# A change to a kernel

A Trainium2 kernel in raw Bass. Each change is traced through the code before it is run; then its result is given, and at the end why.

## The inputs

From the reference program:

~~~python
D_MODEL = 1024
BATCH = 1
SEQ = 512
DEPTH = 1
GRID_W = 64
CTX_LEN = 256
N_HEADS = 8
N_KV_HEADS = 2
HEAD_DIM = 64
GQA_GROUP = N_HEADS // N_KV_HEADS
ATT_WIDTH = N_HEADS * HEAD_DIM
KV_WIDTH = N_KV_HEADS * HEAD_DIM
CONV_WIDTH = D_MODEL - ATT_WIDTH
CONV_GROUPS = 8
CONV_K = 3
WINDOW = 128
BLOCK = 128
ROPE_THETA = 10000.0
N_EXPERTS = 16
EC_CAPACITY_FACTOR = 2
D_EXPERT = 1024
EPS = 1e-6
IN_WIDTH = ATT_WIDTH + 2 * KV_WIDTH + 3 * CONV_WIDTH
SPLIT_POINTS = [ATT_WIDTH, ATT_WIDTH + KV_WIDTH, ATT_WIDTH + 2 * KV_WIDTH,
                ATT_WIDTH + 2 * KV_WIDTH + CONV_WIDTH, ATT_WIDTH + 2 * KV_WIDTH + 2 * CONV_WIDTH]
DEPTH_2 = 2
N_MIXERS = 2
N_POOL_LAYERS = (DEPTH_2 + 1) // 2
N_MLA_LAYERS = DEPTH_2 // 2
POOL_WINDOWS = (2, 4, 8, 16)
N_POOL_GROUPS = len(POOL_WINDOWS)
POOL_GROUP = D_MODEL // N_POOL_GROUPS
N_HEADS_2 = D_MODEL // 128
QK_NOPE = 128
QK_ROPE = 64
QK_HEAD = QK_NOPE + QK_ROPE
V_HEAD = 128
Q_LORA = 3 * D_MODEL // 4
Q_BLOCK = 128
def setup_inputs(seed=0):
    out = dict(first_inputs(seed))
    for name, value in second_inputs(seed + 1).items():
        if name != "x":
            out[name + "_2"] = value
    return out
def setup_inputs(seed=0):
    import zlib
    import numpy as np
    out = dict(_drawn_inputs(seed))
    spreads = {}
    factors = {'ctx': 3.254,
     'b_ada': 4.1,
     'sink': 8.0,
     'g_ffn': 2.806,
     'mla_q_norm_2': 8.0,
     'mla_kv_norm_2': 7.184,
     'mla_q_head_norm_2': 8.0,
     'mla_k_head_norm_2': 8.0}
    for name, (base, spread) in spreads.items():
        noise = np.random.default_rng([zlib.crc32(name.encode()), seed]).standard_normal(out[name].shape)
        drawn = base * np.exp(spread * noise) if base else spread * noise
        out[name] = __import__('jax').numpy.asarray(drawn.astype(out[name].dtype))
    for name, factor in factors.items():
        out[name] = (out[name] * factor).astype(out[name].dtype)
    return out
~~~

## The kernel

This version passes the check below. Parts that the changes do not touch are left out, as marked.

~~~python
from contextlib import ExitStack
import numpy as np
import concourse.bass as bass
from concourse import mybir
F32 = mybir.dt.float32
F32R = mybir.dt.float32r
I32 = mybir.dt.int32
ALU = mybir.AluOpType
ACT = mybir.ActivationFunctionType
AX_X = mybir.AxisListType.X
P = 128
T = 512
C = 256
D = 1024
KD = D // P
# ... lines 16 to 33 left out
COL, NCOLS = {}, 0
for _n, _k in _names:
    COL[_n] = (NCOLS, _k)
# ... lines 37 to 48 left out
    first, rest, before, low = [], [], [], []
# ... lines 50 to 71 left out
    one, two = np.zeros((P, 15), np.float32), np.zeros((P, 14), np.float32)
# ... lines 73 to 96 left out
def build(nc, A, out):
    st = ExitStack()
    with st:
        def sem(name):
            return st.enter_context(nc.semaphore(name))
        base = 16512
        def place(name, shape, dt, at):
            return nc.alloc_sbuf_tensor_at(name, shape, dt, offset=base + at)
        def up(n):
            return (n + 31) // 32 * 32
        KB = 1024
        TILE = T * 4
        X0, HH, HL, G = 0, 16 * KB, 32 * KB, 48 * KB
# ... lines 110 to 113 left out
        CO = TM + 11 * TILE
        x = place("x", [P, KD, T], F32, X0)
        hH = place("hH", [P, KD, T], F32R, HH)
        hL = place("hL", [P, KD, T], F32R, HL)
# ... lines 118 to 127 left out
        cols = place("cols", [P, NCOLS], F32, CO)
# ... lines 129 to 132 left out
        mod = place("mod", [P, 64], F32, c2 + 544)
        gain1 = place("gain1", [P, 3 * KD], F32, c2 + 544 + 256)
        stat = place("stat", [P, 64], F32, c2 + 544 + 256 + 96)
        qstat = place("qstat", [P, 64], F32, c2 + 1152)
        assert base + c2 + 1152 + 256 <= 229368, base + c2 + 1408
        ctx = place("ctx", [P, KD, C], F32, G)
        cH = place("cH", [P, KD, C], F32R, G + 8 * KB)
        cL = place("cL", [P, KD, C], F32R, G + 16 * KB)
        PT = place("PT", [P, 2, 5, T], F32, G)
# ... lines 142 to 148 stand in the diff
        window_first = place("window_first", [P, C + 2 * P], F32, G + 54 * KB)
        vT = place("vT", [P, T + C], F32, G + 67 * KB)
        V = place("V", [P, 6, P], F32, G + 70 * KB)
        conv = place("conv", [P, 4, T], F32, G + 73 * KB)
        rope = place("rope", [P, 2, T], F32, G + 81 * KB)
        window = place("window", [P, C + 3 * P], F32, G + 85 * KB)
        catH, catL = hH, hL
        ring = place("ring", [P, 2 * RING, 1024], F32, G + 24 * KB)
        xt = place("xt", [P, NB, D], F32, G)
# ... lines 158 to 160 left out
        xs = place("xs", [P, D], F32, G + 16 * KB)
# ... lines 162 to 182 left out
        tokH = place("tokH", [P, NB, D], F32R, G)
        tokL = place("tokL", [P, NB, D], F32R, G + 16 * KB)
# ... lines 185 to 203 left out
        V2 = place("V2", [P, NB, D], F32, HL)
# ... lines 205 to 211 left out
        pb = [pair[i // 2][:, 512 * (i % 2):512 * (i % 2) + 512] for i in range(8)]
        def col(name, k=0):
            return cols[:, COL[name][0] + k:COL[name][0] + k + 1]
        def tab(name, n=None):
            a, k = TAB[name]
            return tabs[:, a:a + (n or k)]
        cols_loaded = sem("cols_loaded")
        small_loaded, x_loaded, ctx_loaded = sem("small_loaded"), sem("x_loaded"), sem("ctx_loaded")
# ... lines 220 to 226 stand in the diff
        out_taken = sem("out_taken")
        sq_done, ssq_done, norm_summed = sem("sq_done"), sem("ssq_done"), sem("norm_summed")
        std_done, rstd_done = sem("std_done"), sem("rstd_done")
        x_normed, rstd_both = sem("x_normed"), sem("rstd_both")
        h_raw, h_hi, h_lo = sem("h_raw"), sem("h_hi"), sem("h_lo")
        gate_ready, g_raw = sem("gate_ready"), sem("g_raw")
        silu_done, g_hi, g_lo = sem("silu_done"), sem("g_hi"), sem("g_lo")
# ... lines 234 to 239 left out
        kz_cleared, kz_ready, window_loaded = sem("kz_cleared"), sem("kz_ready"), sem("window_loaded")
# ... lines 241 to 286 left out
        NX, NCTX, NH2, NFIN, N1A, NMA, N2A, N1B, NMB, NKL, NQL, N2B = range(12)
        KT = [KD] * 9 + [KKV, KQ, KD]
# ... lines 289 to 292 left out
        IS_SPLIT = [q not in (NH2, N1A) for q in range(12)]
# ... lines 294 to 296 left out
        LO0 = [sum(k for r, k in enumerate(KT[:q]) if IS_SPLIT[r]) for q in range(12)]
# ... lines 298 to 304 left out
        def bank(tile):
            return 2 * (tile % 2)
# ... lines 307 to 324 left out
        def shifted(n, it, by=4):
# ... lines 326 to 334 left out
        rstd_of[NCTX] = sg[:, 0, :]
# ... lines 336 to 343 left out
        def _(sp):
            sp.dma_start(cols[:, :], A["cols"]).then_inc(cols_loaded, 16)
            def ada(a):
                if 4 <= a < 20:
                    sp.wait_ge(ada_used, a - 3)
                elif a >= 20:
                    sp.wait_ge(ada_added, a - 19)
                k, b = (a // 2, a % 2) if a < 16 else (a % 8, a // 8)
                sp.dma_start(adaw[:, a % 4, :], A["w_ada"][k * P:k * P + P, b * 1024:b * 1024 + 1024])\
                  .then_inc(ada_landed[a % 4], 16)
            def strip(n, src, it=None):
                if n >= STAGE:
                    sp.wait_ge(strip_lo, shifted(n - STAGE + 1, it))
                sp.dma_start(stage[:, n % STAGE, 0:width[n]], src).then_inc(strip_landed[n % STAGE], 16)
# ... lines 358 to 362 left out
            def ffn(n0, f, start=0):
                down = A["down"][f]
                with sp.Fori(start, KF // 2) as i:
                    ffn_tiles(n0, f, i)
                d0 = n0 + 2 * KF
                with sp.Fori(0, KD // 2) as i:
                    for j in range(4):
                        strip(d0 + j, down[i * 4 + j], i)
            for a in range(16):
                ada(a)
# ... lines 373 to 388 stand in the diff
                    strip(W_IN + n, A["w_in"][n])
                if n < 16:
                    ada(16 + 2 * n)
                    ada(17 + 2 * n)
            for n in range(8):
                strip(W_OUT + n, A["w_out"][n])
            def experts(d, it):
                w = 2 * (d % RING)
                sp.dma_start(ring[:, w:w + 2, :], A["experts"][it, d].rearrange("p (e f) -> p e f", e=2)).then_inc(exp_landed[d % RING], 16)
            sp.wait_ge(pv_done, NB)
            sp.wait_ge(pt_act, 32)
            sp.wait_ge(att_lo, NB)
            sp.wait_ge(cat_lo, 4)
            for d in range(8):
                experts(d, 0)
            sp.wait_ge(strip_lo, FFN1A)
            sp.wait_ge(strip_used, FFN1A)
            for d in range(8, RING):
                experts(d, 0)
            with sp.Fori(0, PAIRS - 1) as i:
                for d in range(24):
                    sp.wait_ge(exp_used, i * 24 + (d + 1))
                    experts((d + RING) % 24, i + (d + RING) // 24)
            for d in range(8):
                sp.wait_ge(exp_used, LAST + d + 1)
                experts(d + RING, PAIRS - 1)
            for d in range(4):
                sp.wait_ge(exp_used, LAST + RING + d + 1)
                sp.dma_start(ring[:, 2 * d:2 * d + 2, :], A["experts"][PAIRS - 1, 20 + d].rearrange("p (e f) -> p e f", e=2)).then_inc(exp_landed[d], 16)
# ... lines 418 to 421 left out
            sp.wait_ge(strip_used, POOL)
            sp.dma_start(band_raw[:, :], A["tabs"][:, NTAB:NTAB + NBAND]).then_inc(band_loaded, 16)
            ffn(FFN2A, 1)
            ffn(FFN1B, 2)
            for n in range(9):
                strip(M_IN + n, A["mla_in"][LAT_ORDER[n]])
                if n == 4:
                    sp.wait_ge(strip_used, M_IN)
                    sp.dma_start(posi[:, :], A["positions"]).then_inc(pos_loaded, 16)
                    sp.dma_start(select[:, :, :], A["select"].rearrange("h (k p) -> h k p", p=P)).then_inc(select_loaded, 16)
# ... lines 432 to 437 left out
            sp.wait_ge(h_lo, LO0[N2B])
            sp.dma_start(cmask[:, :], A["causal"]).then_inc(mask_loaded, 16)
            for n in range(8):
                strip(M_OUT + n, A["mla_out"][n])
            ffn(FFN2B, 3)
            for m in range(KD):
                sp.wait_ge(out_taken, T_FFN2B + KF + m + 1)
                sp.dma_start(out[:, m * T:(m + 1) * T], x[:, m, :]).then_inc(out_stored, 16)
            sp.wait_ge(out_stored, 16 * KD)
        @block.gpsimd
# ... lines 448 to 454 stand in the diff
            pool.tensor_copy(band[:, :], band_raw[:, :]).then_inc(band_ready, 1)
            pool.wait_ge(h_lo, LO0[N2B])
            pool.wait_ge(sq_done, SQ0[N2B])
            pool.memset(kr[:, :, :], 0.0).then_inc(kr_cleared, 1)
        @block.scalar
        def _(act):
            def hi(n, it=None):
                if n >= N_STRIPS:
                    return
                landed = 16 * (n // STAGE + 1)
                act.wait_ge(strip_landed[n % STAGE], shifted(landed, it, 16))
                if FFN1A <= n < FFN1A + 2:
                    act.wait_ge(exp_used, LAST + 18)
                elif FFN1A + 2 <= n < FFN1A + 4 and it is None:
                    act.wait_ge(strip_used, FFN1A)
                elif n >= 2:
                    act.wait_ge(strip_used, shifted(n - 1, it))
                act.activation(halves(n)[0], stage[:, n % STAGE, 0:width[n]], ACT.Copy).then_inc(strip_hi, 1)
# ... lines 473 to 476 left out
            def root(q, features, at=6):
                act.wait_ge(norm_summed, q + 1)
                act.wait_ge(ones_set, 2)
                if q:
                    act.wait_ge(rstd_done, q)
                act.activation(std[:, 0:WID[q]], pb[at][:, 0:WID[q]], ACT.Sqrt, bias=eps[:, 0:1], scale=1.0 / features)\
                   .then_inc(std_done, 1)
            def norm_hi(q, dst, shift=None):
                for k in range(KT[q]):
                    act.wait_ge(h_raw, RAW0[q] + k + 1)
                    src = hraw[:, (RAW0[q] + k) % 2, 0:WID[q]]
                    if shift is None:
                        ins = act.activation(dst[:, k, :], src, ACT.Copy)
                    else:
                        ins = act.activation(dst[:, k, :], src, ACT.Identity, bias=mod[:, shift + k:shift + k + 1])
                    ins.then_inc(h_hi, 1)
            def prepare(q, k, src, gain, it=None):
# ... lines 494 to 496 left out
                a = COL[gain][0]
                scale = cols[:, a + k:a + k + 1] if it is None else cols[:, bass.ds(it * 2 + (a + k), 1)]
                dst = (nH if q == NQL else hH)[:, g, :]
                act.activation(dst, src[:, g, :], ACT.Copy, scale=scale).then_inc(h_hi, 1)
            def ffn(n0, t0, f, q):
                def inner(tile, it):
# ... lines 503 to 506 left out
                    act.activation(dst, gf[:, tile % 2, :], ACT.Copy).then_inc(g_hi, 1)
                def tiles(e, it):
                    hi(n0 + e + 2, it)
                    hi(n0 + e + 3, it)
                    inner(e // 2, it)
                    hi(n0 + e + 4, it)
                    hi(n0 + e + 5, it)
                    inner(e // 2 + 1, it)
                if f:
                    hi(n0 + 2)
                    hi(n0 + 3)
                    root(q, D)
                    hi(n0 + 4)
                inner(0, None)
                hi(n0 + 5)
# ... lines 522 to 534 left out
                def down(e, it):
                    hi(d0 + e + 2, it)
                    hi(d0 + e + 3, it)
                    if q1 < 12:
                        added(e // 2, it)
                    hi(d0 + e + 4, it)
                    hi(d0 + e + 5, it)
                    if q1 < 12:
                        added(e // 2 + 1, it)
                with act.Fori(0, KD // 2 - 1) as i:
                    down(0, i)
                down(2 * KD - 4, None)
            act.wait_ge(cols_loaded, 16)
            act.activation(stat[:, 0:16], cols[:, 0:16], ACT.Silu).then_inc(cond_ready, 1)
# ... lines 549 to 564 stand in the diff
            norm_hi(NCTX, cH, shift=48)
            for s in range(18):
                hi(s + 2)
            act.wait_ge(strip_used, 18)
            for k in range(4):
                act.wait_ge(out_taken, 9 + 3 * k)
                act.activation(catH[:, 4 + k, :], conv[:, k, :], ACT.Copy).then_inc(cat_hi, 1)
            def att_exp(u):
                lo_, hi_ = keys(UNITS[u][0])
                act.wait_ge(bias_ready, u + 1)
                p = prob[:, u % 4, 0:C + hi_ - lo_ + 1]
                act.activation(p, p, ACT.Exp, bias=stat[:, 16 + u % 4:17 + u % 4], scale=SCALE1,
                               accum_out=stat[:, 20 + u % 4:21 + u % 4]).then_inc(exp_done, 1)
            def att_turned(u):
# ... lines 579 to 582 left out
                if len(kv_tiles[n]) == 5:
                    act.activation(PT[:, j, 4, a * P:(a + 1) * P], pb[5][:, 0:P], ACT.Copy).then_inc(pt_fifth, 1)
                act.activation(PT[:, j, 0:4, a * P:(a + 1) * P],
                               pb[4 + 2 * (u % 2)][:, :].rearrange("p (k q) -> p k q", k=4), ACT.Copy).then_inc(pt_act, 1)
            def att_out(n):
                act.wait_ge(pv_done, n + 1)
                act.activation(catH[:, 0:4, n * P:(n + 1) * P], pb[7][:, :].rearrange("p (k q) -> p k q", k=4), ACT.Copy)\
# ... lines 590 to 597 left out
            def residual_squares(n0, t0, q, gain=None):
                for s in range(KD):
                    if n0 + s + 2 != FFN1A and n0 + s + 1 != FFN1A:
                        hi(n0 + s + 2)
# ... lines 602 to 619 left out
            act.activation(stat[:, 16:20], pb[7][:, 0:NB], ACT.Sqrt, bias=eps[:, 0:1], scale=1.0 / D).then_inc(std_done, 1)
# ... lines 621 to 626 left out
            def tokens_out(it, p):
                act.wait_ge(gathered, count(it, p, 2, 1))
                act.activation(xs[:, 0:512], pb[6][:, :], ACT.Copy).then_inc(xs_act, 1)
            def tokens_turned(it, p):
                act.wait_ge(xs_turned, count(it, p, 2, 1))
                for k in range(4):
                    ins = act.activation(xsT[:, k, :], pb[2][:, k * P:(k + 1) * P], ACT.Identity, bias=mod[:, 24 + k:25 + k],
                                         scale=gain1[:, 16 + k:17 + k])
                ins.then_inc(xsT_act, 1)
# ... lines 636 to 639 left out
            def hidden_turned(it, p):
                act.wait_ge(hid_turned, count(it, p, 2, 1))
                act.activation(hidT[:, 0:4, :], pb[0][:, :].rearrange("p (k s) -> p k s", k=4), ACT.Copy).then_inc(hidT_act, 1)
            def expert_out(it, p):
                act.wait_ge(exp_used, count(it, p, 24, 24))
                act.activation(xs[:, 0:512], pb[4][:, :], ACT.Copy).then_inc(y_act, 1)
                act.wait_ge(pg_turned, count(it, p, 1, 1))
                act.activation(pickgT[:, :], pb[6][:, :], ACT.Copy).then_inc(pgT_ready, 1)
# ... lines 648 to 662 left out
            for k in range(KD):
                act.wait_ge(x_added, (PAIRS - 1) * KD + k + 1)
                act.activation(hH[:, k, :], x[:, k, :], ACT.Copy, scale=both_gains[:, k:k + 1]).then_inc(h_hi, 1)
# ... lines 666 to 673 left out
            act.activation(stat[:, 0:4], pb[7][:, 0:NB], ACT.Sqrt, bias=eps[:, 0:1], scale=1.0 / D).then_inc(std_done, 1)
            act.wait_ge(both_step, 2)
            act.activation(stat[:, 12:16], stat[:, 8:12], ACT.Sqrt, bias=eps[:, 0:1], scale=1.0 / D).then_inc(std_done, 1)
# ... lines 677 to 680 left out
            act.activation(stat[:, 0:NB], pb[7][:, 0:NB], ACT.Sqrt, bias=eps[:, 0:1], scale=1.0 / D).then_inc(std_done, 1)
            def token_hi(half):
                act.wait_ge(strip_used, POOL + 2 * half + 2)
# ... lines 684 to 720 left out
            def key_out(h):
# ... lines 722 to 724 left out
                else:
                    act.wait_ge(strip_used, M_K + g + 1)
                head_square(1 + h, pb[K_BANKS[g][m]][:, :])
                act.activation(kn[:, h, :], pb[K_BANKS[g][m]][:, :], ACT.Copy).then_inc(keyed, 1)
            def value_out(r):
# ... lines 730 to 732 left out
                else:
                    act.wait_ge(strip_used, M_V + g + 1)
                act.activation(V2[:, i, 512 * g:512 * g + 512], pb[V_BANKS[i]][:, :], ACT.Copy).then_inc(valued, 1)
            def qsum_out(group):
                act.wait_ge(hq_summed, (15, 21)[group])
                act.activation(qsum[group][:, :], pb[4 + group][0:4, :], ACT.Copy).then_inc(qsum_copied, 1)
# ... lines 739 to 778 left out
            def turn_out(u):
# ... lines 780 to 783 left out
                act.activation(pT2[h % 2][:, 0:b + 1, b * P:(b + 1) * P],
                               pb[2 + u % 2][:, 0:(b + 1) * P].rearrange("p (k q) -> p k q", q=P), ACT.Copy).then_inc(pt_act, 1)
            def head_out(h):
                act.wait_ge(pv_done, NB + h + 1)
                act.activation(oH[:, h, :], pb[4 + h % 2][:, :], ACT.Copy).then_inc(att_hi, 1)
            for u in range(MH * NB + LAG + 2):
                if u < MH * NB:
                    soft(u)
                if u == 2:
                    hi(M_OUT + 1)
# ... lines 794 to 800 left out
        def _(pe):
            def three(ps, lhs, rhs, first, last):
                (lh, ll), (rh, rl) = lhs, rhs
                pe.matmul(ps, lh, rh, start=first, stop=False)
                pe.matmul(ps, lh, rl, start=False, stop=False)
                return pe.matmul(ps, ll, rh, start=False, stop=last)
            def weights(n, c, w=P):
                high, low = halves(n)
                return high[:, c:c + w], low[:, c:c + w]
            def norm_sum(q, at=6):
# ... lines 811 to 813 left out
                else:
                    pe.wait_ge(ones_set, 2)
                pe.matmul(pb[at][:, 0:WID[q]], ones[:, :], ssq[:, 0:WID[q]], start=True, stop=True).then_inc(norm_summed, 1)
            def whole(n, tile, kt, high, low, lows_of=None, heads_of=None):
                pe.wait_ge(strip_lo, n + 1)
                pe.wait_ge(out_taken, tile - 1)
                for k in range(kt):
                    if lows_of is not None:
                        pe.wait_ge(h_lo, lows_of + k + 1)
                    if heads_of is not None:
                        pe.wait_ge(att_lo, heads_of + k + 1)
                    mm = three(pb[bank(tile)][:, :], weights(n, k * P), (high[:, k, :], low[:, k, :]), k == 0, k == kt - 1)
                mm.then_inc(strip_used, 1)
            def mod_sum(b):
                pe.wait_ge(ada_added, 8 * (b - 1))
                pe.wait_ge(mod_ready, b)
                for m in range(KD):
                    mm = pe.matmul(pb[7][:, 8 * b + m:8 * b + m + 1], acc[:, b % 2, m * P:(m + 1) * P], ones[:, 0:1], start=True, stop=True)
                mm.then_inc(mod_summed, 1)
            pe.wait_ge(cond_ready, 1)
# ... lines 834 to 865 stand in the diff
                    pe.wait_ge(out_taken, s)
                    if r >= 2:
                        pe.wait_ge(rope_done, r - 1)
                    pe.matmul(pb[4 + r % 2][:, :], tab("turn"), src, start=True, stop=True).then_inc(turned, 1)
                if s in (4, 8, 12, 16):
                    mod_sum(1 + s // 4)
                if s == 9:
                    pe.wait_ge(rope_done, 5)
                    for i in range(6):
                        mm = pe.transpose(pb[4 + i // 4][:, (i % 4) * P:(i % 4 + 1) * P], vT[:, i * P:(i + 1) * P], tab("ident"))
                        if i in (3, 5):
                            mm.then_inc(v_turned, 1)
            def att_scores(u):
# ... lines 879 to 887 left out
                pe.matmul(pb[2 * j][:, 0:C], q, kZ[:, j, T:T + C], start=True, stop=True)
                mm = pe.matmul(pb[2 * j][:, C:2 * C], q, kZ[:, j, lo_:lo_ + C], start=True, stop=True)
                if hi_ - lo_ > C:
                    mm = pe.matmul(pb[2 * j + 1][:, 0:hi_ - lo_ - C], q, kZ[:, j, lo_ + C:hi_], start=True, stop=True)
                mm.then_inc(scored, 1)
            def att_turn(u):
# ... lines 894 to 897 left out
                for k in range(tiles):
# ... lines 899 to 902 left out
                    mm = pe.transpose(dst, prob[:, u % 4, k * P:(k + 1) * P], tab("ident"))
                mm.then_inc(p_turned, 1)
            def att_values(n):
                pe.wait_ge(pt_act, 8 * n + 8)
                pe.wait_ge(v_ready, 2)
                if n == 0:
                    pe.wait_ge(mod_ready, 6)
# ... lines 910 to 917 left out
            def mixed_out(s, features):
                pe.wait_ge(strip_lo, W_OUT + s + 1)
# ... lines 920 to 951 left out
            for s in range(2):
                mixed_out(s, range(4)).then_inc(strip_used, 1)
# ... lines 954 to 1057 left out
            pe.wait_ge(strip_lo, FFN1A + 2)
            for k in range(KD):
                pe.wait_ge(h_lo, LO0[NFIN] + k + 1)
                for part in range(2):
                    mm = three(pb[bank(T_FFN1A) + part][:, :], weights(FFN1A + part, k * P), (hH[:, k, :], hL[:, k, :]), k == 0, k == KD - 1)
                    if k == KD - 1:
                        mm.then_inc(strip_used, 1)
# ... lines 1065 to 1081 left out
            def ffn(n0, t0, f, q):
                lows = LO0[q]
                def inner(tile, it, waits):
                    for part in range(2):
# ... lines 1086 to 1088 left out
                        pe.wait_ge(strip_lo, shifted(n + 1, it))
                        if part == 0:
                            pe.wait_ge(out_taken, T_POOL + 5 if f == 1 and waits else shifted(t0 + tile - 1, it, 2))
                        for k in range(KD):
                            if waits and part == 0:
                                pe.wait_ge(h_lo, lows + k + 1)
                            mm = three(pb[bank(t0 + tile) + part][:, :], weights(n, k * P), (hH[:, k, :], hL[:, k, :]), k == 0, k == KD - 1)
                        mm.then_inc(strip_used, 1)
                def outer(m, it):
                    t = t0 + KF + m
                    for half in range(2):
                        n = n0 + 2 * KF + 2 * m + half
                        pe.wait_ge(strip_lo, shifted(n + 1, it))
# ... lines 1102 to 1107 left out
                        mm.then_inc(strip_used, 1)
# ... lines 1109 to 1121 left out
            def token_product(g):
# ... lines 1123 to 1136 left out
                mm.then_inc(strip_used, 1)
# ... lines 1138 to 1177 left out
            def turn(r, src):
# ... lines 1179 to 1186 left out
                pe.matmul(pb[7 - r % 2][:, :], tab("turn"), src, start=True, stop=True).then_inc(turned, 1)
# ... lines 1188 to 1210 left out
            def keys_of(g, m):
                n = M_K + g
                if m == 0:
                    pe.wait_ge(strip_lo, n + 1)
# ... lines 1215 to 1222 left out
                for k in range(KKV):
                    if g == m == 0:
                        pe.wait_ge(h_lo, LO0[NKL] + k + 1)
                    mm = three(pb[K_BANKS[g][m]][:, :], weights(n, (2 * m + k) * P), (nH[:, KQ + k, :], nL[:, KQ + k, :]), k == 0, k == KKV - 1)
                mm.then_inc(k_made if m < 3 else strip_used, 1)
            def queries(s):
                n = M_Q + s
                pe.wait_ge(strip_lo, n + 1)
# ... lines 1231 to 1237 left out
                for k in range(KQ):
                    if s == 0:
                        pe.wait_ge(h_lo, LO0[NQL] + k + 1)
                    mm = three(pb[bank(T_MQ + s)][:, :], weights(n, k * P), (nH[:, k, :], nL[:, k, :]), k == 0, k == KQ - 1)
                mm.then_inc(strip_used, 1)
            def values_of(g, i):
                n = M_V + g
                r = NB * g + i
                if i == 0:
                    pe.wait_ge(strip_lo, n + 1)
# ... lines 1248 to 1254 left out
                mm.then_inc(v_made if i < 3 else strip_used, 1)
# ... lines 1256 to 1335 left out
        def _(dve):
            def lo(n, it=None):
# ... lines 1338 to 1342 left out
                dve.tensor_tensor(low, stage[:, n % STAGE, 0:w], high, ALU.subtract).then_inc(strip_lo, 1)
            def clear(q):
                if q:
                    dve.wait_ge(norm_summed, q)
                dve.memset(ssq[:, :], 0.0).then_inc(ssq_done, 1)
            def add(q, k, it=None, src=None):
                dve.wait_ge(sq_done, shifted(SQ0[q] + k + 1, it, 2))
                dve.wait_ge(ssq_done, shifted(SS0[q] + k + 1, it, 2))
                w = WID[q]
                dve.tensor_tensor(ssq[:, 0:w], ssq[:, 0:w], sq[:, (SQ0[q] + k) % 2, 0:w] if src is None else src, ALU.add).then_inc(ssq_done, 1)
# ... lines 1353 to 1355 left out
            def norm_low(q, src, gain, high, low, shift=None):
                w = WID[q]
                dve.wait_ge(rstd_done, q + 1)
                for k in range(KT[q] + 1):
                    if k < KT[q]:
                        if q or k >= 2:
                            dve.wait_ge(h_hi, HI0[q] + max(k - 1, 0))
                            dve.wait_ge(h_lo, LO0[q] + (max(k - 1, 0) if low is not None else 0))
                        dve.scalar_tensor_tensor(out=hraw[:, (RAW0[q] + k) % 2, 0:w], in0=src[:, k, :], scalar=gain(k),
                                                 in1=rstd_of[q][:, 0:w], op0=ALU.mult, op1=ALU.mult).then_inc(h_raw, 1)
                    if k and low is not None:
                        dve.wait_ge(h_hi, HI0[q] + k)
                        raw = hraw[:, (RAW0[q] + k - 1) % 2, 0:w]
                        if shift is None:
                            ins = dve.tensor_tensor(low[:, k - 1, :], raw, high[:, k - 1, :], ALU.subtract)
                        else:
                            ins = dve.scalar_tensor_tensor(out=low[:, k - 1, :], in0=raw, scalar=mod[:, shift + k - 1:shift + k],
                                                           in1=high[:, k - 1, :], op0=ALU.add, op1=ALU.subtract)
                        ins.then_inc(h_lo, 1)
            def lowered(q, k, src, gain, it=None):
                g = k if it is None else it * 2 + k
                a = COL[gain][0]
                scale = cols[:, a + k:a + k + 1] if it is None else cols[:, bass.ds(it * 2 + (a + k), 1)]
                high, low = (nH, nL) if q == NQL else (hH, hL)
                dve.wait_ge(h_hi, shifted(HI0[q] + k + 1, it, 2))
                dve.scalar_tensor_tensor(out=low[:, g, :], in0=src[:, g, :], scalar=scale, in1=high[:, g, :],
                                         op0=ALU.mult, op1=ALU.subtract).then_inc(h_lo, 1)
            def ada(a):
# ... lines 1384 to 1390 stand in the diff
                    dve.tensor_scalar(acc[:, b % 2, :], w, v, None, ALU.mult).then_inc(ada_added, 1)
                else:
                    dve.wait_ge(ada_added, a - 16)
# ... lines 1394 to 1400 stand in the diff
                dve.wait_ge(mod_ready, need)
                dve.scalar_tensor_tensor(out=gain1[:, dst:dst + 8], in0=mod[:, scale_col:scale_col + 8], scalar=1.0,
                                         in1=cols[:, COL[g][0]:COL[g][0] + 8], op0=ALU.add, op1=ALU.mult).then_inc(gain_ready, 1)
            dve.wait_ge(cols_loaded, 16)
# ... lines 1405 to 1422 stand in the diff
            norm_low(NX, x, lambda k: gain1[:, k:k + 1], hH, hL, shift=0)
            invert(NCTX)
            norm_low(NCTX, ctx, lambda k: gain1[:, 8 + k:9 + k], cH, cL, shift=48)
            def rope_finish(dst, rot, sine, cosine, tmp, r0):
                dve.wait_ge(turned, r0 + 1)
                if r0:
                    dve.wait_ge(rope_done, r0)
# ... lines 1430 to 1432 left out
                if r0 == 0:
                    dve.tensor_tensor(kZ[0:64, 0, 0:T], dst[0:64, :], tmp[0:64, :], ALU.add).then_inc(kz_ready, 1)
                    dve.tensor_tensor(kZ[64:128, 1, 0:T], dst[64:128, :], tmp[64:128, :], ALU.add).then_inc(rope_done, 1)
                else:
                    dve.tensor_tensor(dst, dst, tmp, ALU.add).then_inc(rope_done, 1)
            for s in range(18):
# ... lines 1439 to 1442 left out
                dve.wait_ge(strip_used, s + 1)
                ps = pb[bank(s)][:, :]
                if s < 2:
                    dst = (kT, vT)[s]
                    dve.tensor_copy(dst[:, 0:T], ps)
                    if s == 0:
                        dve.wait_ge(kz_cleared, 2)
                        dve.tensor_copy(kZ[0:64, 0, T:T + C], pb[bank(s) + 1][0:64, 0:C])
                        dve.tensor_copy(kZ[64:128, 1, T:T + C], pb[bank(s) + 1][64:128, 0:C]).then_inc(out_taken, 1)
                    else:
                        dve.tensor_copy(vT[:, T:T + C], pb[bank(s) + 1][:, 0:C]).then_inc(out_taken, 1)
                elif s < 6:
                    dve.tensor_copy(qT[:, s - 2, :], ps).then_inc(out_taken, 1)
                else:
                    i, part = divmod(s - 6, 3)
                    w3 = [cols[:, COL["conv_w"][0] + 3 * i + j:COL["conv_w"][0] + 3 * i + j + 1] for j in range(3)]
# ... lines 1459 to 1461 left out
                    elif part == 1:
# ... lines 1463 to 1467 left out
                        dve.scalar_tensor_tensor(out=y[:, 1:T], in0=u[:, 0:T - 1], scalar=w3[0], in1=y[:, 1:T],
                                                 op0=ALU.mult, op1=ALU.add).then_inc(conv_part, 1)
                        dve.wait_ge(conv_part, 3 * i + 2)
                        dve.scalar_tensor_tensor(out=y[:, 0:T - 1], in0=u[:, 1:T], scalar=w3[2], in1=y[:, 0:T - 1],
                                                 op0=ALU.mult, op1=ALU.add).then_inc(conv_part, 1)
# ... lines 1473 to 1481 left out
                if s == 11:
                    dve.wait_ge(v_turned, 2)
                    dve.tensor_copy(V[:, 0:4, :], pb[4][:, :].rearrange("p (k d) -> p k d", k=4)).then_inc(v_ready, 1)
                    dve.tensor_copy(V[:, 4:6, :], pb[5][:, 0:C].rearrange("p (k d) -> p k d", k=2)).then_inc(v_ready, 1)
# ... lines 1486 to 1490 left out
            def att_soft(u):
# ... lines 1492 to 1505 left out
                dve.tensor_tensor_reduce(prob[:, u % 4, 0:w], pair[j][:, 0:w], (window if n else window_first)[:, 0:w], 1.0, -3e38,
                                         ALU.add, ALU.max, m2).then_inc(masked, 1)
# ... lines 1508 to 1532 left out
            def residual(n0, t0, q, gain, after=None):
                clear(q)
                for s in range(KD):
                    if n0 + s + 2 != FFN1A and n0 + s + 1 != FFN1A:
                        lo(n0 + s + 2)
                    dve.wait_ge(strip_used, n0 + s + 1)
# ... lines 1539 to 1551 left out
            dve.tensor_tensor(wr_shift[:, :, :], wr[:, :, :], mod[:, 24:32].unsqueeze(2).broadcast_to([P, KD, E]), ALU.mult).then_inc(wr_scaled, 1)
            clear(NH2)
            for s in range(KD):
                if W_OUT + s + 2 < FFN1A:
                    lo(W_OUT + s + 2)
                dve.wait_ge(strip_used, W_OUT + s + 1)
                dve.scalar_tensor_tensor(out=x[:, s, :], in0=pb[bank(T_OUT + s)][:, :], scalar=mod[:, 16 + s:17 + s], in1=x[:, s, :],
                                         op0=ALU.mult, op1=ALU.add).then_inc(out_taken, 1)
# ... lines 1560 to 1569 left out
            for i in range(NB):
                dve.scalar_tensor_tensor(out=af[:, i, :], in0=pb[5][:, i * E:(i + 1) * E], scalar=stat[:, 20 + i:21 + i], in1=shift_row[:, :],
                                         op0=ALU.mult, op1=ALU.add).then_inc(logits_done, 1)
# ... lines 1573 to 1591 left out
            dve.tensor_tensor_scan(scan[:, :], work[:, 1, :], work[:, 1, :], 0.0, ALU.add, ALU.max).then_inc(top_step, 1)
# ... lines 1593 to 1599 left out
            dve.tensor_tensor(both_gains, cols[:, COL["g_final"][0]:COL["g_final"][0] + KD],
                              cols[:, COL["ffn1a"][0]:COL["ffn1a"][0] + KD], ALU.mult).then_inc(gain_ready, 1)
            def picks(it, p, weighted):
                for k in range(NB):
                    for j in range(2):
                        e = slice(2 * p + j, 2 * p + j + 1) if it is None else bass.ds(it * 2 + (2 * p + j), 1)
                        o = (pickg if weighted else pick)[:, k, 64 * j:64 * j + 64]
                        if weighted:
                            ins = dve.tensor_scalar(o, tab("slot"), posT[:, k, e], af[:, k, e], ALU.is_equal, ALU.mult)
                        else:
                            ins = dve.tensor_scalar(o, tab("slot"), posT[:, k, e], stat[:, 20 + k:21 + k], ALU.is_equal, ALU.mult)
                ins.then_inc(pickg_ready if weighted else pick_ready, 1)
# ... lines 1612 to 1614 left out
            def tokens_turned(it, p):
                dve.wait_ge(xs_turned, count(it, p, 2, 2))
                for k in range(4):
                    ins = dve.tensor_scalar(xsT[:, 4 + k, :], pb[3][:, k * P:(k + 1) * P], gain1[:, 20 + k:21 + k], mod[:, 28 + k:29 + k],
                                            ALU.mult, ALU.add)
                ins.then_inc(xsT_dve, 1)
# ... lines 1621 to 1628 left out
            def expert_out(it, p):
                dve.wait_ge(exp_used, count(it, p, 24, 24))
                dve.tensor_copy(xs[:, 512:1024], pb[5][:, :]).then_inc(y_dve, 1)
                for k in range(KD):
                    dve.wait_ge(scattered, count(it, p, KD, k + 1))
                    dve.scalar_tensor_tensor(out=x[:, k, :], in0=pb[7 - k % 2][:, :], scalar=mod[:, 40 + k:41 + k], in1=x[:, k, :],
                                             op0=ALU.mult, op1=ALU.add).then_inc(x_added, 1)
# ... lines 1636 to 1656 left out
            def both(k):
                dve.wait_ge(h_hi, HI0[NFIN] + k + 1)
                dve.scalar_tensor_tensor(out=hL[:, k, :], in0=x[:, k, :], scalar=both_gains[:, k:k + 1], in1=hH[:, k, :],
                                         op0=ALU.mult, op1=ALU.subtract).then_inc(h_lo, 1)
# ... lines 1661 to 1691 left out
                    dve.tensor_scalar(sq[:, r, i * P:(i + 1) * P], tab("ident"), column[:, i:i + 1], None, ALU.mult).then_inc(both_step, 1)
# ... lines 1693 to 1852 left out
            def mean_squares(group):
# ... lines 1854 to 1861 left out
                for b in range(NB):
                    ins = dve.tensor_scalar(qstat[:, 8 + 4 * b:12 + 4 * b], pb[4 + group][:, 4 * b:4 * b + 4], qstat[:, 4 + b:5 + b], None, ALU.mult)
# ... lines 1864 to 2018 left out
~~~

## The check

Each version is built for the chip and then run in the instruction-level simulator with its race detector on. The run must end, and the outputs must be finite and agree with the reference within bounds. A version can fail by a data race, a semaphore race, a deadlock, NaN or inf, wrong values, a read of memory that it has not written, or a refusal by the build. The simulator fills memory that was never written with NaN and refuses most reads of bytes that still belong to an earlier tile.

## Change 1, to the kernel above

~~~diff
--- before.py
+++ after.py
@@ -142,7 +142,6 @@
         adaw = place("adaw", [P, 4, 1024], F32, G + 24 * KB)
         prob = place("prob", [P, 4, 648], F32, G + 24 * KB)
         acc = place("acc", [P, 2, 1024], F32, G + 40 * KB)
-        mod_row = place("mod_row", [2, 2048], F32, G + 48 * KB)
         qT = place("qT", [P, 4, T], F32, G + 56 * KB)
         kT = place("kT", [P, T], F32, G + 64 * KB)
         kZ = place("kZ", [P, 2, T + C], F32, G + 48 * KB)
@@ -220,7 +219,6 @@
         ones_set = sem("ones_set")
         ada_landed = [sem(f"ada_landed{i}") for i in range(4)]
         cond_ready, ada_used, ada_added = sem("cond_ready"), sem("ada_used"), sem("ada_added")
-        mod_rowed = sem("mod_rowed")
         mod_summed, mod_ready, gain_ready = sem("mod_summed"), sem("mod_ready"), sem("gain_ready")
         strip_landed = [sem(f"strip_landed{i}") for i in range(STAGE)]
         strip_hi, strip_lo, strip_used = sem("strip_hi"), sem("strip_lo"), sem("strip_used")
@@ -373,16 +371,15 @@
                 if a == 3:
                     sp.dma_start(x[:, :, :], A["x"].rearrange("p (k t) -> p k t", k=KD)).then_inc(x_loaded, 16)
                     sp.dma_start(tabs[:, :], A["tabs"][:, 0:NTAB]).then_inc(small_loaded, 16)
-                if a == 7:
+                if a == 9:
                     strip(W_IN, A["w_in"][0])
                     strip(W_IN + 1, A["w_in"][1])
-                if a == 9:
+                if a == 11:
                     sp.dma_start(ctx[:, :, :], A["ctx"].rearrange("p (k t) -> p k t", k=KD)).then_inc(ctx_loaded, 16)
             sp.dma_start(rope[:, :, :], A["rope"].rearrange("p (k t) -> p k t", k=2)).then_inc(small_loaded, 16)
             sp.dma_start(wr[:, :, :], A["w_router"].rearrange("p (k e) -> p k e", k=KD)).then_inc(wr_loaded, 16)
             for n in range(18):
                 if n == 6:
-                    sp.wait_ge(mod_summed, 2)
                     sp.dma_start(window[:, :], A["window"][:, 0:C + 3 * P]).then_inc(window_loaded, 16)
                     sp.dma_start(window_first[:, :], A["window"][:, C + 3 * P:2 * C + 5 * P]).then_inc(window_loaded, 16)
                 if n >= 2:
@@ -448,7 +445,7 @@
         def _(pool):
             pool.memset(ones[:, :], 1.0).then_inc(ones_set, 1)
             pool.memset(eps[:, :], EPS).then_inc(ones_set, 1)
-            pool.wait_ge(mod_summed, 2)
+            pool.wait_ge(ones_set, 2)
             pool.memset(kZ[64:128, 0, :], 0.0).then_inc(kz_cleared, 1)
             pool.memset(kZ[0:64, 1, :], 0.0).then_inc(kz_cleared, 1)
             pool.wait_ge(band_loaded, 16)
@@ -549,16 +546,12 @@
             act.wait_ge(x_loaded, 16)
             for k in range(KD):
                 square(NX, k, x[:, k, :])
+            root(NX, D)
+            hi(0)
+            hi(1)
             act.wait_ge(ctx_loaded, 16)
             for k in range(KD):
                 square(NCTX, k, ctx[:, k, :])
-            root(NX, D)
-            hi(0)
-            hi(1)
-            act.wait_ge(small_loaded, 32)
-            for half in range(4):
-                act.wait_ge(ada_used, 15 + half // 2)
-                act.activation(mod_row[:, half * 512:(half + 1) * 512], pb[half][0:2, :], ACT.Copy).then_inc(mod_rowed, 1)
             root(NCTX, D)
             act.wait_ge(mod_ready, 2)
             norm_hi(NX, hH, shift=0)
@@ -834,32 +827,31 @@
             for a in range(16):
                 k, b = a // 2, a % 2
                 pe.wait_ge(ada_landed[a % 4], 16 * (a // 4 + 1))
-                for half in range(2):
-                    mm = pe.matmul(pb[2 * b + half][0:2, :], stat[:, k:k + 9:8], adaw[:, a % 4, half * 512:(half + 1) * 512],
-                                   start=(k == 0), stop=(k == KD - 1))
+                for m in range(KD):
+                    mm = pe.matmul(pb[b][:, 2 * m:2 * m + 2], adaw[:, a % 4, m * P:(m + 1) * P], stat[:, k:k + 9:8],
+                                   start=(k == m == 0), stop=(k == m == KD - 1))
                 mm.then_inc(ada_used, 1)
-                if a == 11:
+                if a == 9:
                     norm_sum(NX)
             norm_sum(NCTX)
-            for m in range(2 * KD):
-                if m % 4 == 0:
-                    pe.wait_ge(mod_rowed, m // 4 + 1)
-                mm = pe.transpose(pb[7][:, 2 * m:2 * m + 2], mod_row[:, m * P:(m + 1) * P], tab("ident", 2)[0:2, :])
-            mm.then_inc(mod_summed, 2)
+            pe.wait_ge(strip_lo, 2)
+            for k in range(KD):
+                pe.wait_ge(h_lo, LO0[NX] + k + 1)
+                for s in range(2):
+                    three(pb[bank(s)][:, :], weights(s, k * P), (hH[:, k, :], hL[:, k, :]), k == 0, k == KD - 1)
+            for k in range(KD):
+                pe.wait_ge(h_lo, LO0[NCTX] + k + 1)
+                for s in range(2):
+                    mm = three(pb[bank(s) + 1][:, 0:C], weights(s, k * P), (cH[:, k, :], cL[:, k, :]), k == 0, k == KD - 1)
+                    if k == KD - 1:
+                        mm.then_inc(strip_used, 1)
             for s in range(18):
-                pe.wait_ge(strip_lo, s + 1)
                 if s >= 2:
+                    pe.wait_ge(strip_lo, s + 1)
                     pe.wait_ge(out_taken, s - 1)
-                for k in range(KD):
-                    if s == 0:
-                        pe.wait_ge(h_lo, LO0[NX] + k + 1)
-                    mm = three(pb[bank(s)][:, :], weights(s, k * P), (hH[:, k, :], hL[:, k, :]), k == 0, k == KD - 1)
-                if s < 2:
                     for k in range(KD):
-                        if s == 0:
-                            pe.wait_ge(h_lo, LO0[NCTX] + k + 1)
-                        mm = three(pb[bank(s) + 1][:, 0:C], weights(s, k * P), (cH[:, k, :], cL[:, k, :]), k == 0, k == KD - 1)
-                mm.then_inc(strip_used, 1)
+                        mm = three(pb[bank(s)][:, :], weights(s, k * P), (hH[:, k, :], hL[:, k, :]), k == 0, k == KD - 1)
+                    mm.then_inc(strip_used, 1)
                 if s in ROT_AT:
                     r = ROT_AT[s]
                     src = kT[:, 0:T] if r == 0 else qT[:, r - 1, :]
@@ -1384,7 +1376,7 @@
                 b, k = divmod(a, KD)
                 dve.wait_ge(ada_landed[a % 4], 16 * (a // 4 + 1))
                 if k == 0 and b >= 4:
-                    dve.wait_ge(mod_summed, b - 1)
+                    dve.wait_ge(mod_summed, b - 3)
                 w, v = adaw[:, a % 4, :], stat[:, k:k + 1]
                 if k == 0:
                     dve.wait_ge(cond_ready, 1)
@@ -1394,7 +1386,7 @@
                     dve.scalar_tensor_tensor(out=acc[:, b % 2, :], in0=w, scalar=v, in1=acc[:, b % 2, :],
                                              op0=ALU.mult, op1=ALU.add).then_inc(ada_added, 1)
             def mod_take(b):
-                dve.wait_ge(mod_summed, b + 1)
+                dve.wait_ge(mod_summed, b - 1)
                 bias = cols[:, COL["b_ada"][0] + 8 * b:COL["b_ada"][0] + 8 * b + 8]
                 dve.tensor_tensor(mod[:, 8 * b:8 * b + 8], pb[7][:, 8 * b:8 * b + 8], bias, ALU.add).then_inc(mod_ready, 1)
             def mod_gain(dst, scale_col, g, need):
@@ -1405,18 +1397,22 @@
             sink = cols[:, COL["sink"][0]:COL["sink"][0] + H]
             dve.tensor_scalar(stat[:, 40:48], sink, -1.0, None, ALU.mult).then_inc(gain_ready, 1)
             dve.tensor_scalar(stat[:, 48:56], sink, 1.0 / SCALE1, None, ALU.mult).then_inc(gain_ready, 1)
-            for q in (NX, NCTX):
-                clear(q)
-                for k in range(KD):
-                    add(q, k)
+            clear(NX)
+            for k in range(KD):
+                add(NX, k)
+            clear(NCTX)
             invert(NX)
             lo(0)
             lo(1)
+            for k in range(KD):
+                add(NCTX, k)
             dve.wait_ge(small_loaded, 32)
-            dve.wait_ge(mod_summed, 2)
-            bias = cols[:, COL["b_ada"][0]:COL["b_ada"][0] + 16]
+            dve.wait_ge(ada_used, 16)
             for j, at in ((0, 0), (1, 48)):
-                dve.tensor_tensor(mod[:, at:at + 16], pb[7][:, j:32:2], bias, ALU.add).then_inc(mod_ready, 1)
+                for b in range(2):
+                    bias = cols[:, COL["b_ada"][0] + 8 * b:COL["b_ada"][0] + 8 * b + 8]
+                    ins = dve.tensor_tensor(mod[:, at + 8 * b:at + 8 * b + 8], pb[b][:, j:16:2], bias, ALU.add)
+                ins.then_inc(mod_ready, 1)
             mod_gain(0, 8, "g_mix", 2)
             mod_gain(8, 56, "g_mix", 2)
             dve.wait_ge(gain_ready, 4)
~~~

### Trace

1. The diff, hunk by hunk.
- Tiles: `mod_row` (G+48..56 KB, over `kZ` and `window_first`) goes.
- Semaphores: `mod_rowed` goes.
- SP: strips 0 and 1 move from a=7 to a=9, `ctx` from a=9 to a=11, and the `mod_summed` wait before `window` goes.
- Pool: the wait before the `kZ` memsets becomes `ones_set` 2.
- ACT: `root(NX)`, `hi(0)`, `hi(1)` move ahead of the ctx squares; the `mod_row` copies and a `small_loaded` wait go.
- PE: ada products go transposed into `pb[0]`/`pb[1]`, columns 0:16; `norm_sum(NX)` moves to a=9; the transposes go; strips 0 and 1 interleave over k.
- DVE: `mod_summed` thresholds drop by 2; NX and NCTX sums are split around `invert(NX)`; `mod` is read from `pb[0]`, `pb[1]`.

2. Tiles. Who else holds G+48..56 KB? `kZ` is 2*768*4 = 6 KB at 48..54, `window_first` 512*4 = 2 KB at 54..56, `acc` ends at 48, `qT` starts at 56. The only printed early tenant was `mod_row`. The Pool memsets may therefore run at once, and `dve.wait_ge(kz_cleared, 2)` still orders DVE behind them. The window loads overwrite nothing printed. `window` lies at G+85..87.5 KB, behind `rope` (81..85). Tiles placed in left-out lines cannot be checked.

3. Ada product shapes. Stationary `adaw[:, a % 4, m*P:(m+1)*P]` is 128x128 fp32; moving `stat[:, k:k+9:8]` picks columns k and k+8, so 128x2; output `pb[b][:, 2m:2m+2]` is 128x2 in one bank. Both inputs lie in SBUF with matching dtype. Column 2m+j then holds modulation row m*128+p of half b for condition j, which is the orientation needed.

4. Does the start flag lose partial sums? `start=(k == m == 0)` is true only at k=0, m=0, once per bank (a=0 for bank 0, a=1 for bank 1). The Trainium skill's PSUM page says such a matmul clears the bits over the whole bank and its quadrants, and a later one without it overwrites where the bit is clear. At k=0, m=1: columns 2:4 are clear, so they are overwritten. At a=2 (k=1, m=0): columns 0:2 have bits set, so they accumulate. At a=14 (k=7, m=7): the last accumulation, stop. The groups use disjoint columns and all 128 partitions, which is the idiom that page allows. A start on every m would have cleared the neighbours; it is not there.

5. Reading the result. `dve.wait_ge(ada_used, 16)` follows a=15's increment on m=7, and matmuls complete in program order. `pb[b][:, j:16:2]` has 8 columns, bias is 8 columns, destination `mod[:, at+8b : at+8b+8]`: 0:8, 8:16, 48:56, 56:64. One PSUM input and one SBUF input are legal for VectorE. Only the b=1 instruction increments `mod_ready`, giving 2 in all. Is the b=0 part covered? `mod_gain` reads 8:16 and 56:64, both written by incrementing instructions. ACT reads shifts 0:8 and 48:56 after `mod_ready` 2; each is followed on the DVE queue by an incrementing instruction, and the VectorE page says the next op does not start until the pipe empties, unless it is not held. Here all start at partition 0, so the held rule alone would not order them; but ACT's use comes after the full j=1 pair for columns 0:8. For 48:56 the covering instruction is the adjacent b=1 op. That adjacency deserves care: the kernel already covers a plain `dve.tensor_copy(kT...)` by the later `out_taken` increment, and the queue is strict FIFO with in-order streaming, so the later op's last write follows the earlier one's.

6. Banks 0 and 1 reused. Could PE write `pb[0]` while DVE still reads `mod` out of it? `pe.wait_ge(h_lo, LO0[NX] + k + 1)` needs `norm_low(NX)`, which comes behind `mod_gain`, behind `mod_ready` 2. Ordered. `pb[2]` is untouched before; `pb[1]` and `pb[3]` are written after all NX products.

7. Interleaved strips. k=0: s=0 into `pb[0]` and s=1 into `pb[2]`, start. k=7: stop. Then ctx into `pb[1][:, 0:256]` and `pb[3][:, 0:256]`. At k=7, s=0 increments `strip_used` to 1, then s=1 to 2. At 1, DVE reads `pb[0]` and `pb[1]` while PE finishes `pb[3]`: different banks. `hi(2)` waits `strip_used` 1 and overwrites strip 0's high half, whose last use comes no later than that matmul. `strip_lo` 2 is waited once, before either strip's weights are read. s=2 waits `strip_lo` 3 and `out_taken` 1, then writes `pb[0]`; s=17 waits 18 and 16. Total `strip_used` is 18, as before. `ROT_AT` stays outside the `if`, with its own `out_taken` wait.

8. Deadlock around the norms. SP: `ada(9)` waits `ada_used` 6, `ada(11)` 8, `ada(13)` 10, which a=9 increments ahead of `norm_sum(NX)`; `ada(14)` waits 11. PE at a=9 stalls for the NX sum: `x` was issued at a=3, ACT squares, DVE adds. Then `norm_summed` is 1; ACT's `root(NX)` runs, DVE's `clear(NCTX)` and `invert(NX)` follow. `lo(0)` needs `hi(0)`, which needs strip 0, issued at a=9 behind `ada_used` 6. ACT then squares ctx, issued at a=11 behind `ada_used` 8. DVE adds NCTX; PE sums it after a=15; `root(NCTX)` waits `rstd_done` 1, already given. `norm_low(NX)` needs `h_hi` from `norm_hi(NX)`, behind `root(NCTX)`, which is free of DVE's later work. No cycle appears.

9. `pb[6]` and `ssq`. Can `norm_sum(NCTX)` write `pb[6]` while ACT reads it in `root(NX)`? Lines 811 to 813 are left out, but the NCTX adds now stand behind `invert(NX)` on DVE, hence behind that root, provided `invert`, also left out, waits `std_done` as `root`'s `rstd_done` handshake implies. `clear(NCTX)` waits `norm_summed` 1 before zeroing `ssq`; the `ssq_done` count order (clear, 8 adds, clear, 8 adds) is unchanged.

10. Thresholds. `mod_sum(2)` now makes `mod_summed` 1, `mod_sum(5)` makes 4. `mod_take(b)` waits b-1: 1 for b=2, 4 for b=5. `ada` with b=4 waits 1, so `mod_sum(2)` has read `acc[:, 0]`; b=5 waits 2, for `acc[:, 1]`. Consistent. `mod_sum(2)` itself waits `mod_ready` 2.

11. The removed `small_loaded` wait on ACT. DVE's 32 covers tabs and rope. PE's first printed `tab("turn")` follows `out_taken`, and its strips follow `h_lo`, both behind that DVE wait; ACT is behind `mod_ready` 2. The deleted `mod_rowed` has no printed waiter left.

12. Weighing. No printed line yields a fault. The riskiest new access is the modulation read of `pb[0]`/`pb[1]`, whose sums rest on a single start per bank; `start=(k == m == 0)` and `dve.wait_ge(ada_used, 16)` close it, and `h_lo` closes the banks' reuse. What remains is left-out placement and helper waits. The forecast is that the version should pass.

Verdict before the run: it passes the check (chance of passing: 88 in 100).

### Result

The version passed the check. It also gave the right result on a Trainium2 chip.

## Why change 1 passed

A near version failed with a data race:

~~~text
RaceCondition: Serialization hazard (Pool instruction with Q7 core 4 writing SBUF partitions 64-79 then Pool instruction with Q7 core 0 writing SBUF partitions 64-79): the earlier instruction is Pool instruction #6 and engine Pool is only synchronized with Pool instructions through #4 when the current instruction issues; two Q7 cores both reading, or both writing, the same 16 SBUF partitions at the same time can corrupt data and hang the Pool engine (seen on trn2 hardware). Make the Pool engine wait for the earlier instruction's completion before it issues the current one.
Earlier instruction:
[cut]
~~~

From that version to this one:

~~~diff
--- before.py
+++ after.py
@@ -446,4 +446,5 @@
             pool.memset(ones[:, :], 1.0).then_inc(ones_set, 1)
             pool.memset(eps[:, :], EPS).then_inc(ones_set, 1)
+            pool.wait_ge(ones_set, 2)
             pool.memset(kZ[64:128, 0, :], 0.0).then_inc(kz_cleared, 1)
             pool.memset(kZ[0:64, 1, :], 0.0).then_inc(kz_cleared, 1)
~~~

The likeliest break was the removed `pool.wait_ge(mod_summed, 2)`. Besides guarding `mod_row`'s bytes, it ordered the Pool engine behind itself: in the old version, `root(NX, D)` on ACT waits for `ones_set` 2 before the `mod_row` copies, and PE waits for those copies before incrementing `mod_summed`.

The rule comes from the message, with the settled core counting: two Q7 cores must not both write the same 16 partitions at the same time, and cores count from the operand's start partition. The placements of `ones` and `eps` are not printed; core 4 on 64-79, as the message reports, means that the earlier operand starts at partition 0. `kZ[64:128, 0, :]` starts at 64, so core 0 writes 64-79.

The near version lacks only `pool.wait_ge(ones_set, 2)`, and fails on exactly core 4 then core 0 at 64-79. The message says "Pool instruction #6" with synchronization "only" through #4; #6 is likely the `eps` memset. Both memsets increment `ones_set`, so the new wait covers both. The GPSIMD page likewise says consecutive Pool instructions are no barrier between cores.

The next memset, `kZ[0:64, 1, :]`, shares no partitions with the one before it. The passing version also gave the right result on a chip.

The trace in hindsight. The forecast was right, but the decisive risk was missed. Step 1 records the `ones_set` 2 wait; no step asks what it orders within Pool.

One sentence of step 2 is false: "The Pool memsets may therefore run at once". The first of them, `kZ[64:128, 0, :]`, may run only once Pool knows the `ones` and `eps` memsets complete, here by the wait for `ones_set` 2, as the near version's race shows; free bytes were not enough.

The recounted numbers of steps 3, 4, 6, 7, 8 and 10 hold. Step 5's claim that a later DVE op's last write follows the earlier one's is an inference; step 7 assumes `halves`, step 9 `invert`, both left out. The pass shows that the checker found no fault in these places; it proves no ordering inference.

To carry over. When a removed cross-engine wait stood between Pool instructions whose operands start at different partitions, check whether it also made Pool wait for its own earlier writes, and which line now does so.
